# A change to a kernel

A Trainium2 kernel in Tile. Each change is traced through the code before it is run; then its result is given, and at the end why.

## The inputs

From the reference program:

~~~python
D_MODEL = 1024
BATCH = 1
SEQ = 512
DEPTH = 1
H_A = 8
DK_A = 64
DV_A = 64
W_A = H_A * DV_A
CONV_K = 4
CHUNK = 64
H_B = 8
DH_B = 64
W_B = H_B * DH_B
HI = 8
DI = 64
TOPK_MAX = 256
Q_BLOCK = 128
ROT_DIM = DH_B // 4
ROPE_THETA = 500000.0
D_FF = 2816
PLE_DIM = 256
EPS = 1e-6
MIX_SIZES = (W_A, W_A, W_A, W_A, H_A, H_A,
             W_B, W_B, W_B, HI * DI, DI, HI,
             D_MODEL, D_MODEL)
MIX_COLS = sum(MIX_SIZES)
kernel_name = "hybrid_gdn_dsa_macaron_layer"
_drawn_inputs = setup_inputs
def setup_inputs(seed: int = 0) -> dict:
    key = jax.random.key(seed)
    ks = iter(jax.random.split(key, 40))
    f32 = jnp.float32
    L, D = DEPTH, D_MODEL
    def nrm(shape, fan_in):
        return jax.random.normal(next(ks), shape, f32) * (fan_in ** -0.5)
    def gain(shape):
        return 1.0 + 0.02 * jax.random.normal(next(ks), shape, f32)
    x = jax.random.normal(next(ks), (BATCH, SEQ, D), f32)
    p = jax.random.normal(next(ks), (DEPTH, BATCH, SEQ, PLE_DIM), f32)
    a_log = jnp.log(jax.random.uniform(next(ks), (L, H_A), f32, 1.0, 16.0))
    dt = jnp.exp(jax.random.uniform(next(ks), (L, H_A), f32, math.log(0.001), math.log(0.1)))
    dt_bias = dt + jnp.log(-jnp.expm1(-dt))
    return {
        "x": x,
        "p": p,
        "ffn1_norm_pre": gain((L, D)),
        "ffn1_norm_post": gain((L, D)),
        "ffn1_w_in": nrm((L, D, 2 * D_FF), D),
        "ffn1_w_out": nrm((L, D_FF, D), D_FF),
        "mix_norm_pre": gain((L, D)),
        "mix_norm_post": gain((L, D)),
        "mix_w_in": nrm((L, D, MIX_COLS), D),
        "conv_w": nrm((L, CONV_K, 3 * W_A), CONV_K),
        "a_log": a_log,
        "dt_bias": dt_bias,
        "dn_norm_g": gain((L, DV_A)),
        "idx_k_norm_g": gain((L, DI)),
        "w_br_a": nrm((L, W_A, D), W_A),
        "w_br_b": nrm((L, W_B, D), W_B),
        "mix_w_out": nrm((L, D, D), D),
        "ffn2_norm_pre": gain((L, D)),
        "ffn2_norm_post": gain((L, D)),
        "ffn2_w_in": nrm((L, D, 2 * D_FF), D),
        "ffn2_w_out": nrm((L, D_FF, D), D_FF),
        "ple_norm_pre": gain((L, D)),
        "ple_norm_post": gain((L, D)),
        "ple_w_gate": nrm((L, D, D), D),
        "ple_w_proj": nrm((L, PLE_DIM, D), PLE_DIM),
    }
def setup_inputs(seed=0):
    import zlib
    import numpy as np
    out = dict(_drawn_inputs(seed))
    spreads = {}
    factors = {'ffn1_norm_post': 3.006,
     'mix_norm_post': 4.682,
     'dn_norm_g': 16.342,
     'idx_k_norm_g': 30.776,
     'ffn2_norm_pre': 22.813,
     'ffn2_norm_post': 35.961,
     'ple_norm_pre': 32.154,
     'ple_norm_post': 23.688}
    for name, (base, spread) in spreads.items():
        noise = np.random.default_rng([zlib.crc32(name.encode()), seed]).standard_normal(out[name].shape)
        drawn = base * np.exp(spread * noise) if base else spread * noise
        out[name] = __import__('jax').numpy.asarray(drawn.astype(out[name].dtype))
    for name, factor in factors.items():
        out[name] = (out[name] * factor).astype(out[name].dtype)
    return out
~~~

## The kernel

This version passes the check below. Parts that the changes do not touch are left out, as marked.

~~~python
from contextlib import ExitStack
import concourse.bass as bass
import concourse.tile as tile
from concourse import mybir
from concourse._compat import with_exitstack
F32 = mybir.dt.float32
F32R = mybir.dt.float32r
AF = mybir.ActivationFunctionType
ALU = mybir.AluOpType
AX = mybir.AxisListType
PSUM = bass.MemoryType.PSUM
DRAM = bass.MemoryType.DRAM
T = 512
D = 1024
KT = 8
FT = 22
EPS = 1e-6
BIG = 1e30
FILL = -3.3e38
TAKEN = -3.4e38
C_ID, C_TRI, C_CB, C_COS, C_SIN = 0, 128, 256, 384, 416
C_N = 448
P_CONV, P_ALOG, P_DT, P_DN, P_IK = 0, 48, 56, 64, 128
P_N = 192
G_F1, G_MIX, G_F2, G_PLE = 0, 2, 4, 6
@with_exitstack
def layer_kernel(ctx, tc, x, pT, wf1, wo1, wfm, wsm, wtm, wbr, wout, wf2, wo2, wgate, wproj,
                 gains, consts, params, out, dbg=None):
    nc = tc.nc
    V, A, G, PE, SY = nc.vector, nc.scalar, nc.gpsimd, nc.tensor, nc.sync
    cp = ctx.enter_context(tc.tile_pool(name="cp", bufs=1))
    wp = ctx.enter_context(tc.tile_pool(name="wp", bufs=3))
    up = ctx.enter_context(tc.tile_pool(name="up", bufs=1))
    sp = ctx.enter_context(tc.tile_pool(name="sp", bufs=2))
    hp = ctx.enter_context(tc.tile_pool(name="hp", bufs=1))
    dp = ctx.enter_context(tc.tile_pool(name="dp", bufs=1, space=DRAM))
    pp_ = ctx.enter_context(tc.tile_pool(name="psum", bufs=4, space=PSUM))
# ... lines 38 to 40 left out
    def pool(name, side="left"):
        return tc.tile_pool(name=name, bufs=1, reuse_waits="tile", side=side)
    def mmp(name="mm"):
        return pp_.tile([128, 512], F32, name=name, tag="mm")
    def axp(name="ax"):
        return pp_.tile([128, 512], F32, name=name, tag="ax")
    def dump(name, ap):
        if dbg is not None and name in dbg:
            SY.dma_start(dbg[name], ap)
    cst = cp.tile([128, C_N], F32, name="cst")
    prm = cp.tile([128, P_N], F32, name="prm")
    ident = cst[:, C_ID:C_ID + 128]
# ... lines 53 to 56 left out
    ones = cp.tile([128, 128], F32, name="ones")
    V.memset(ones, 1.0)
    mhalf = cp.tile([128, 32], F32, name="mhalf")
    V.memset(mhalf, -0.5)
    def rsqrt(out_, in_, n, inner=None):
        e = mhalf[:, :n]
        if inner:
            e = e.rearrange("p (a b) -> p a b", b=inner)
        G.tensor_tensor(out_, in_, e, op=ALU.pow)
    def gain_row(i):
        return bass.AP(tensor=gains.tensor, offset=gains.offset + i * D, ap=[[0, 128], [1, D]])
    def wchunk(src, n=1024, dst=None):
        raw = wp.tile([128, 1024], F32, name="raw", tag="raw", bufs=2)
        SY.dma_start(raw[:, :n], src)
        if dst is None:
            hi = wp.tile([128, 1024], F32R, name="whi", tag="whi", bufs=3)
            lo = wp.tile([128, 1024], F32R, name="wlo", tag="wlo", bufs=3)
        else:
            hi, lo = dst
        A.copy(hi[:, :n], raw[:, :n])
        V.tensor_sub(lo[:, :n], raw[:, :n], hi[:, :n].bitcast(F32))
        return hi, lo
    def mm3(ps, l, r, start, stop):
        PE.matmul(ps, l[0], r[0], start=start, stop=False)
        PE.matmul(ps, l[0], r[1], start=False, stop=False)
        PE.matmul(ps, l[1], r[0], start=False, stop=stop)
    def cols(pair, a, b):
        return pair[0][:, a:b], pair[1][:, a:b]
    def tr(dst, src, n=128):
        PE.transpose(dst, src, ident[:n, :n])
    SEG = (slice(0, 256), slice(256, 512))
    ALL = slice(0, T)
    def new_u():
        return (up.tile([128, KT, T], F32R, name="uhi"), up.tile([128, KT, T], F32R, name="ulo"))
    def u_at(u, k, n):
        return u[0][:, k, n], u[1][:, k, n]
    def inv_rms(ss, half):
        ms = sp.tile([128, 1], F32, name="ms", bufs=4)
        f = 4.0 if half else 1.0
        V.tensor_scalar(ms, ss, f / D, f * EPS, op0=ALU.mult, op1=ALU.add)
        r = sp.tile([128, 1], F32, name="rinv", bufs=4)
        rsqrt(r, ms, 1)
        return r
    def make_u(tt, h, gn, u, t):
        hs = sp.tile([128, 1], F32, name="hs", bufs=4)
# ... lines 102 to 104 left out
        tk = slice(tt * 128, tt * 128 + 128)
# ... lines 106 to 114 left out
    def out_proj(nj, load, lhs, order1, order2, held, half, ys, gp, finish, evac=None, lead=0):
        sums = [sp.tile([128, 2], F32, name=f"sums{tt}", bufs=1) for tt in range(4)]
        junk = env.tail.tile([128, T], F32, name="junk")
        def part(ps, tt, w, j, start, stop):
            tk = slice(tt * 128, tt * 128 + 128)
            for i in range(2):
                mm3(ps, lhs(2 * j + i, tk), cols(w, i * 512, i * 512 + 512), start and i == 0, stop and i == 1)
        def done(tt, ch, ps):
            c = slice(ch * 512, ch * 512 + 512)
            src = ps
            if evac is not None:
                src = evac(tt, c, ps)
            A.activation(junk, src, AF.Square, accum_out=sums[tt][:, ch:ch + 1])
            V.tensor_tensor(ys[tt][:, c], src, gp[:, c], op=ALU.mult)
        def close(tt):
            ss = sp.tile([128, 1], F32, name="ss", bufs=4)
            V.tensor_tensor(ss, sums[tt][:, 0:1], sums[tt][:, 1:2], op=ALU.add)
            finish(tt, inv_rms(ss, half))
# ... lines 133 to 153 left out
    def start_tiles(tiles, u):
        for si, n in enumerate(SEG):
            for i, (w, r, ev) in enumerate(tiles):
                ps = (mmp if si == 0 else axp)("p0")
                for k in range(KT):
                    mm3(ps[:r, n], cols(w, k * r, (k + 1) * r), u_at(u, k, n), k == 0, k == KT - 1)
                ev(n, ps)
    def sandwich_tail(h, ys, gn, u):
        def finish(tt, r):
            V.scalar_tensor_tensor(h[:, tt, :], ys[tt], r, h[:, tt, :], op0=ALU.mult, op1=ALU.add)
            make_u(tt, h, gn, u, ys[tt])
        return finish
    def start_weights(fp, wf):
        for i in range(4):
            dst = None
            if i >= 2:
                dst = (fp.tile([128, 1024], F32R, name=f"xh{i}", tag=f"hid{10 + 2 * i}"),
                       fp.tile([128, 1024], F32R, name=f"xl{i}", tag=f"hid{11 + 2 * i}"))
            yield wchunk(wf[i], dst=dst)
    def ffn(fp, wf, wo, h, u, gi, gn_i, first):
# ... lines 174 to 176 left out
        def ev(f, part):
            def run(n, ps):
                if part == 0:
                    t = g[f] = sp.tile([128, T], F32, name="gt", tag="t512", bufs=2)
                    A.activation(t[:, n], ps[:, n], AF.Silu)
                else:
                    t = g[f]
                    V.tensor_tensor(t[:, n], ps[:, n], t[:, n], op=ALU.mult)
                    A.copy(hid[f][:, 0, n], t[:, n])
                    V.tensor_sub(hid[f][:, 1, n], t[:, n], hid[f][:, 0, n].bitcast(F32))
            return run
        def hid_tile(f):
            return fp.tile([128, 2, T], F32R, name=f"hid{f}")
# ... lines 190 to 199 left out
        gp = fp.tile([128, D], F32, name="gp")
        gn = fp.tile([128, D], F32, name="gn")
        A.dma_start(gp, gain_row(gi))
        A.dma_start(gn, gain_row(gn_i))
        ys = [fp.tile([128, D], F32, name=f"ys{tt}") for tt in range(4)]
        u2 = new_u()
        def load(ch, j, a):
            dst = None
            if a is not None and a < 3:
                dst = [fp.tile([128, 1024], F32R, name=f"xo{a}{i}", tag=f"hid{2 * a + i}") for i in range(2)]
            return wchunk(wo[ch, j], dst=dst)
# ... lines 211 to 214 left out
    hdram = dp.tile([128, 4, D], F32, name="hdram")
    gd = dp.tile([16, 128, T], F32, name="gd")
    ybd = dp.tile([128, KT, T], F32, name="ybd")
    dgd = dp.tile([4, 32, 32, 32], F32, name="dgd")
    zd = dp.tile([4, 32, 32, 32], F32, name="zd")
    rowd = dp.tile([2, 4, 8, 128], F32, name="rowd")
    h = hp.tile([128, 4, D], F32, name="h", tag="hz")
    with pool("f1") as fp:
        gn = fp.tile([128, D], F32, name="gn")
        xt = [fp.tile([128, D], F32, name=f"ys{i}") for i in range(2)]
        grow = fp.tile([128, D], F32, name="grow", tag="hid20")
# ... lines 226 to 231 left out
        for tt in range(2, 4):
# ... lines 233 to 242 left out
        for tt in range(4):
            make_u(tt, h, gn, u, xt[tt % 2])
        u = ffn(fp, wf1, wo1, h, u, G_F1 + 1, G_MIX, first)
        for tt in range(4):
            SY.dma_start(hdram[:, tt, :], h[:, tt, :])
    dump("h1", hdram)
    with pool("mx") as mx:
        mix_pool = ExitStack()
        mp = mix_pool.enter_context(pool("mixp"))
        sm = mp.tile([128, 4, 88], F32, name="sm")
        def fm_mm(ps, w):
            for k in range(KT):
                mm3(ps, cols(w, k * 128, (k + 1) * 128), u_at(u, k, ALL), k == 0, k == KT - 1)
        def conv_mm(j):
            w = wchunk(wfm[j])
            ps = mmp("pc")
            fm_mm(ps, w)
            y = sp.tile([128, T], F32, name="cy", tag="t512", bufs=2)
            cw = prm[:, P_CONV + 4 * j:P_CONV + 4 * j + 4]
            A.activation(y, ps, AF.Copy, scale=cw[:, 3:4])
            for i in (2, 1, 0):
                d = 3 - i
                V.scalar_tensor_tensor(y[:, d:], ps[:, :T - d], cw[:, i:i + 1], y[:, d:], op0=ALU.mult, op1=ALU.add)
            if j < 8:
                dst = (qT, kT)[j // 4][:, j % 4, :]
            else:
                dst = mx.tile([128, T], F32, name="vfm", tag="gst", bufs=2)
            A.activation(dst, y, AF.Silu)
            return dst
        def conv_tr(j, dst):
            pr = j % 4
            pt = axp("pct")
            for c in range(4):
                tr(pt[:, c * 128:c * 128 + 128], dst[:, c * 128:c * 128 + 128])
            pt = pt.rearrange("p (c h d) -> p c h d", h=2, d=64)
            hs = slice(2 * pr, 2 * pr + 2)
            def by_head(a):
                return a[:, :, hs][:, :, :, None].to_broadcast([128, 4, 2, 64])
            def tok(a):
                return a[:, :, pr * 128:pr * 128 + 128].rearrange("p c (h d) -> p c h d", d=64)
            if j < 8:
                sq = mx.tile([128, T], F32, name="sq", tag="grl", bufs=2).rearrange("p (c h d) -> p c h d", h=2, d=64)
                A.activation(sq, pt, AF.Square)
                V.tensor_reduce((ssq, ssk)[j // 4][:, :, hs], sq, axis=AX.X, op=ALU.add)
            if j >= 8:
                V.tensor_tensor(tok(vbt), pt, by_head(rkb), op=ALU.mult)
            elif j >= 4:
                V.tensor_tensor(tok(kd), pt, by_head(ex[:, 2]), op=ALU.mult)
        def gate_ev(j):
            t = mx.tile([128, T], F32, name="gst", bufs=2)
            def run(n, ps):
                A.activation(t[:, n], ps[:, n], AF.Tanh, scale=0.5)
                if n.stop == T:
                    SY.dma_start(gd[j], t)
            return run
        def gate_tile(j):
            w = wchunk(wfm[12 + j])
            pg = mmp("pg")
            fm_mm(pg, w)
            gate_ev(j)(ALL, pg)
        def gate_load(j):
            t = mx.tile([128, T], F32, name="grl", bufs=2)
            SY.dma_start(t, gd[j])
            return t
        def tm_group(g, evac, after=None):
            for ch in range(2):
                w = [wchunk(wtm[4 * g + 2 * ch + i]) for i in range(2)]
                for tt in range(4):
                    tk = slice(tt * 128, tt * 128 + 128)
                    ps = mmp("ptm")
                    for k in range(KT):
                        c = (k % 4) * 256
                        mm3(ps[:, :256], u_at(u, k, tk), cols(w[k // 4], c, c + 256), k == 0, k == KT - 1)
                    evac(tt, slice(ch * 256, ch * 256 + 256), ps[:, :256])
                    if after is not None:
                        after()
        sx = [mp.tile([128, 2, 1024], F32R, name="sx0", tag="kT"), mp.tile([128, 2, 1024], F32R, name="sx1", tag="kd")]
        sx = [None, None] + [(t[:, 0], t[:, 1]) for t in sx]
        smT = sp.tile([128, T], F32, name="smT", tag="t512", bufs=2)
        start_tiles([(wchunk(wsm, 704, dst=sx[0]), 88, lambda n, ps: A.copy(smT[:88, n], ps[:88, n]))] +
                    [(wchunk(wfm[12 + j], dst=sx[i + 1]), 128, gate_ev(j)) for i, j in enumerate((8, 9, 10))], u)
        kT = mp.tile([128, 4, T], F32, name="kT")
        kd = mp.tile([128, 4, T], F32, name="kd")
        vbt = mp.tile([128, 4, T], F32, name="vbt")
        att_pool, dsa_pool, gdn_pool = ExitStack(), ExitStack(), ExitStack()
        tp = att_pool.enter_context(pool("att", "right"))
        ap = dsa_pool.enter_context(pool("dsa"))
        qT = mp.tile([128, 4, T], F32, name="qT", tag="qT")
        pst = axp("psmt")
        for tt in range(4):
# ... lines 333 to 335 left out
        def rope(x, hd):
            xv = x.rearrange("p t (h d) -> p t h d", d=64)
            a, b = xv[:, :, :, 0:8], xv[:, :, :, 8:16]
            cb = cos[:, :, None, :].to_broadcast([128, 4, hd, 8])
            sb = sin[:, :, None, :].to_broadcast([128, 4, hd, 8])
            t = [ap.tile([128, 4, hd, 8], F32, name=f"rp{i}", tag=f"rp{i}_{hd}", bufs=1) for i in range(4)]
            V.tensor_tensor(t[0], a, cb, op=ALU.mult)
            V.tensor_tensor(t[1], b, sb, op=ALU.mult)
            V.tensor_tensor(t[2], b, cb, op=ALU.mult)
            V.tensor_tensor(t[3], a, sb, op=ALU.mult)
            V.tensor_tensor(a, t[0], t[1], op=ALU.subtract)
            V.tensor_tensor(b, t[2], t[3], op=ALU.add)
        hz = hp.tile([128, 2, 4, T], F32, name="hz")
        qbT, kbT = hz[:, 0], hz[:, 1]
        ki = ap.tile([128, 4, 128], F32, name="ki")
        kiT = ap.tile([128, T], F32, name="kiT")
        wq = ap.tile([128, 4, 8], F32, name="wq")
        V.tensor_scalar(wq, sm[:, :, 80:88], 8.0 ** -0.5, None, op0=ALU.mult)
        ks = sm[:, :, 16:80]
        ksq = ap.tile([128, 4, 64], F32, name="ksq", bufs=1)
        A.activation(ksq, ks, AF.Square)
        kss = sp.tile([128, 4], F32, name="kss", bufs=1)
        V.tensor_reduce(kss, ksq, axis=AX.X, op=ALU.add)
        V.tensor_scalar(kss, kss, 1.0 / 64, EPS, op0=ALU.mult, op1=ALU.add)
        rki = sp.tile([128, 4], F32, name="rki", bufs=1)
# ... lines 361 to 366 left out
        def tm_to_fm(src, dst):
            for pr in range(4):
                pt = axp("ptr")
                for tt in range(4):
                    tr(pt[:, tt * 128:(tt + 1) * 128], src[:, tt, pr * 128:(pr + 1) * 128])
                A.copy(dst[:, pr, :], pt)
        def group_rope(g, f, tag, dst, after=None):
            x = ap.tile([128, 4, T], F32, name=f"tm{g}", tag=tag)
            tm_group(g, lambda tt, c, ps: A.activation(x[:, tt, c], ps, AF.Copy, scale=f), after)
            rope(x, 8)
            tm_to_fm(x, dst)
        qiT = ap.tile([128, 4, T], F32, name="qiT", tag="qi")
        group_rope(0, 0.125, "tmA", qiT)
        pki = axp("pki")
        for tt in range(4):
# ... lines 382 to 384 left out
        for tt in range(1, 4):
            S = 128 * (tt + 1)
            sc = tp.tile([128, S], F32, name=f"sc{tt}")
            for hd in range(8):
# ... lines 389 to 392 left out
                rl = tp.tile([128, T], F32, name="rl", tag="at", bufs=3)
# ... lines 394 to 405 left out
        def drip(n):
            for _ in range(min(n, len(rounds))):
                tt, r = rounds.pop(0)
                sc = works[tt - 1]
                m8 = sp.tile([128, 8], F32, name="m8", bufs=3)
                V.max(m8, sc)
                V.match_replace(sc, m8, sc, TAKEN)
                if r == 15:
                    V.tensor_scalar(sc, sc, TAKEN, BIG, op0=ALU.not_equal, op1=ALU.mult)
        def g32(name):
            return mp.tile([128, 4, 8], F32, name=name)
        def bc64(ap_):
            return ap_[:, :, None].to_broadcast([128, 8, 64])
        def v64(ap_):
            return ap_.rearrange("p (h d) -> p h d", d=64)
        xa, ax_, e, s_, s2, acc, g_, beta = [g32(n) for n in ("xa", "axx", "ee", "ss", "s2", "sacc", "gg", "beta")]
# ... lines 422 to 424 left out
        V.tensor_scalar(s_, e, 2.0, None, op0=ALU.add)
        V.reciprocal(s_, s_)
        V.tensor_tensor(s_, s_, e, op=ALU.mult)
        V.tensor_tensor(s2, s_, s_, op=ALU.mult)
# ... lines 429 to 432 left out
        V.scalar_tensor_tensor(acc, acc, 2.0, s_, op0=ALU.mult, op1=ALU.mult)
        V.scalar_tensor_tensor(acc, xa, 0.0, acc, op0=ALU.max, op1=ALU.add)
        eal = mp.tile([128, 8], F32, name="eal")
        A.activation(eal, prm[:, P_ALOG:P_ALOG + 8], AF.Exp)
        V.scalar_tensor_tensor(g_, acc, -1.0, eal[:, None, :].to_broadcast([128, 4, 8]),
                               op0=ALU.mult, op1=ALU.mult)
        A.activation(beta, sm[:, :, 8:16], AF.Exp, scale=-1.0)
        V.tensor_scalar(beta, beta, 1.0, None, op0=ALU.add)
        V.reciprocal(beta, beta)
        pgc = axp("pgc")
        PE.matmul(pgc[:, 0:32], tri, g_.rearrange("p a b -> p (a b)"), start=True, stop=True)
        PE.matmul(pgc[:, 32:64], ones, g_.rearrange("p a b -> p (a b)"), start=True, stop=True)
        gcs = mp.tile([128, 3, 4, 8], F32, name="gcs")
        A.copy(gcs[:, 0], pgc[:, 0:32].rearrange("p (a b) -> p a b", b=8))
        A.copy(gcs[:, 1], pgc[:, 32:64].rearrange("p (a b) -> p a b", b=8))
        V.tensor_tensor(gcs[:, 2], gcs[:, 1], gcs[:, 0], op=ALU.subtract)
        ex = mp.tile([128, 3, 4, 8], F32, name="ex")
        A.activation(ex, gcs, AF.Exp)
        ngc = g32("ngc")
        V.tensor_scalar(ngc, gcs[:, 0], -1.0, None, op0=ALU.mult)
        dump("gg", g_)
        group_rope(1, -0.125, "tmC", qbT, lambda: drip(1))
        group_rope(2, 1.0, "tmA", kbT, lambda: drip(1))
        vb = tp.tile([128, 4, T], F32, name="vb")
        tm_group(3, lambda tt, c, ps: A.activation(vb[:, tt, c], ps, AF.Copy), lambda: drip(1))
        dsa_pool.close()
        for j in range(11, 14):
            gate_tile(j)
            drip(4)
        ssq, ssk, rq, rk, s8, s82, rkb, sbt = [g32(n) for n in ("ssq", "ssk", "rq", "rk", "s8", "s82", "rkb", "sbt")]
        rows = mp.tile([128, 2, 4, 8], F32, name="rows")
        late = []
        for j in list(range(4, 8)) + list(range(4)) + list(range(8, 12)):
            drip(1)
            late.append((j, conv_mm(j)))
            if j != 4:
                conv_tr(*late.pop(0))
            if j == 0:
                V.tensor_scalar(ssk, ssk, EPS, None, op0=ALU.add)
                rsqrt(rk, ssk, 32, 8)
            if j == 2:
                tc.keep_in_program_order(V.tensor_tensor(rkb, rk, beta, op=ALU.mult))
                V.tensor_copy(rows[:, 0], gcs[:, 0])
                V.tensor_tensor(rows[:, 1], rkb, rk, op=ALU.mult)
                V.scalar_tensor_tensor(sbt, rows[:, 1], -1.0, ex[:, 0], op0=ALU.mult, op1=ALU.mult)
            if j == 8:
                V.tensor_scalar(ssq, ssq, EPS, None, op0=ALU.add)
                rsqrt(rq, ssq, 32, 8)
            if j == 10:
                tc.keep_in_program_order(V.tensor_scalar(s8, rq, 0.125, None, op0=ALU.mult))
                V.tensor_tensor(s82, s8, s8, op=ALU.mult)
        drip(99)
        for j in range(14, 16):
            gate_tile(j)
        prow = axp("prow")
        tr(prow[:64, 0:128], rows.rearrange("p s a b -> p (s a b)"))
        rowT = mp.tile([128, 128], F32, name="rowT")
        A.copy(rowT[:64], prow[:64, 0:128])
        SY.dma_start(rowd.rearrange("s a b t -> (s a b) t"), rowT[:64])
        gp = gdn_pool.enter_context(pool("gdn"))
        BT = gp.tile([128, 32, 128], F32, name="BT")
        KQs = gp.tile([128, 32, 128], F32, name="KQs")
        def chunk_blocks():
            for c in range(4):
                tk = slice(c * 128, c * 128 + 128)
                us = slice(8 * c, 8 * c + 8)
                kbr = mx.tile([128, 4, 128], F32, name="kbr", tag="grl", bufs=2)
                for hh in range(2):
                    SY.dma_start(kbr[64 * hh:64 * hh + 64], rowd[1, c, hh::2][None].to_broadcast([64, 4, 128]))
                V.tensor_tensor(kbr, kT[:, :, tk], kbr, op=ALU.mult)
                for h4 in range(2):
                    DT = sp.tile([128, 4, 128], F32, name="DT", tag="t512", bufs=2)
                    SY.dma_start(DT, rowd[0, c, 4 * h4:4 * h4 + 4][None].to_broadcast([128, 4, 128]))
                    G.affine_select(DT, DT, pattern=[[0, 4], [1, 128]], compare_op=ALU.is_ge, fill=-BIG,
                                    base=0, channel_multiplier=-1)
                    V.tensor_tensor(DT, DT, gcs[:, 0, c, 4 * h4:4 * h4 + 4][:, :, None].to_broadcast([128, 4, 128]),
                                    op=ALU.subtract)
                    A.activation(DT, DT, AF.Exp)
                    pA = [mmp("pA") for _ in range(2)]
                    for i2 in range(2):
                        pr = 2 * h4 + i2
                        for hh in range(2):
                            hb = slice(64 * hh, 64 * hh + 64)
                            PE.matmul(pA[hh][:, i2 * 128:i2 * 128 + 128], kT[hb, pr, tk], kbr[hb, pr, :],
                                      start=True, stop=True)
                            PE.matmul(pA[hh][:, 256 + i2 * 128:384 + i2 * 128], kT[hb, pr, tk], qT[hb, pr, tk],
                                      start=True, stop=True)
                    for hh in range(2):
                        u0 = 8 * c + 4 * h4 + hh
                        d2 = DT[:, hh::2, :]
                        for dst, o in ((BT, 0), (KQs, 256)):
                            V.tensor_tensor(dst[:, u0:u0 + 3:2, :], pA[hh][:, o:o + 256].rearrange("p (a b) -> p a b", b=128),
                                            d2, op=ALU.mult)
                    yield
                for b in range(4):
                    bs = slice(32 * b, 32 * b + 32)
                    SY.dma_start(dgd[b, us].rearrange("u j i -> j u i"), BT[bs, us, bs])
        blocks = chunk_blocks()
        ob_hi = mx.tile([128, 4, T], F32R, name="ob_hi", tag="oa")
        ob_lo = mx.tile([128, 4, T], F32R, name="ob_lo", tag="ol")
        units = [(tt, 2 * p + i) for p in range(4) for tt in (3, 0, 2, 1) for i in range(2)]
        ats, pts, pos = {}, {}, {}
        def att_soft(i):
            tt, hd = units[i]
            S = 128 * (tt + 1)
            b, pr = 64 * (hd % 2), hd // 2
            pa = axp("pat")
            PE.matmul(pa[:, :S], qbT[b:b + 64, pr, tt * 128:tt * 128 + 128], kbT[b:b + 64, pr, :S],
                      start=True, stop=True)
            at = tp.tile([128, T], F32, name="at", bufs=3)
            nm = sp.tile([128, 1], F32, name="nm", bufs=4)
            V.tensor_tensor_reduce(at[:, :S], pa[:, :S], bias[tt], 1.0, BIG, ALU.add, ALU.min, nm)
            sm1 = sp.tile([128, 1], F32, name="sm1", bufs=4)
            A.activation(at[:, :S], at[:, :S], AF.Exp, bias=nm, scale=-1.0, accum_out=sm1)
            rs = sp.tile([128, 1], F32, name="rs", bufs=4)
            V.reciprocal(rs, sm1)
            dg = tp.tile([128, 128], F32, name="dg", bufs=3)
            V.tensor_scalar(dg, ident, rs, None, op0=ALU.mult)
            ats[i] = at, dg
        def att_tr(i):
            tt, hd = units[i]
            S = 128 * (tt + 1)
            at, dg = ats.pop(i)
            ppt = axp("ppt")
            for s_ in range(tt + 1):
                PE.matmul(ppt[:, s_ * 128:(s_ + 1) * 128], at[:, s_ * 128:(s_ + 1) * 128], dg, start=True, stop=True)
            pt = tp.tile([128, T], F32, name="pt", bufs=2)
            (A.copy if hd % 4 else V.tensor_copy)(pt[:, :S], ppt[:, :S])
            pts[i] = pt
        def att_pv(i):
            tt, hd = units[i]
            tk = slice(tt * 128, tt * 128 + 128)
            b, pr = 64 * (hd % 2), hd // 2
            if hd % 2 == 0:
                pos[0] = mmp("pob")
            po, pt = pos[0], pts.pop(i)
            for s_ in range(tt + 1):
                PE.matmul(po[b:b + 64, 0:128], vb[:, s_, hd * 64:(hd + 1) * 64],
                          pt[:, s_ * 128:(s_ + 1) * 128], start=s_ == 0, stop=s_ == tt)
            if hd % 2 == 1:
                A.activation(ob_hi[:, pr, tk], po[:, 0:128], AF.Copy, scale=0.5)
                V.scalar_tensor_tensor(ob_lo[:, pr, tk], po[:, 0:128], 0.5, ob_hi[:, pr, tk].bitcast(F32),
                                       op0=ALU.mult, op1=ALU.subtract)
        for i in range(len(units) + 3):
            if i < len(units):
                att_soft(i)
            if i >= 4 and i % 3 == 1:
                next(blocks, None)
            if i == 1:
                conv_tr(*late.pop())
            if 0 <= i - 2 < len(units):
                att_tr(i - 2)
            if 0 <= i - 3 < len(units):
                att_pv(i - 3)
        dump("obT", ob_hi.bitcast(F32))
        for _ in blocks:
            pass
        att_pool.close()
        gp2 = gdn_pool.enter_context(pool("gdn2", "right"))
        def g2(name, shape=(128, T)):
            return gp2.tile(list(shape), F32, name=name, tag="g2", bufs=8)
        def g4(name, shape=(128, 32, 32)):
            return gp2.tile(list(shape), F32, name=name, tag="g4", bufs=2)
        hz = hp.tile([128, 4, 32, 32], F32, name="hz2", tag="hz")
        Dg, Zt = hz[:, 0], hz[:, 1]
        SY.dma_start(Dg, dgd.rearrange("b u j i -> (b u) j i"))
        V.memset(Zt, 0.0)
        V.memset(Zt.rearrange("p a b -> p (a b)")[:, 0:1024:33], 1.0)
        ztmp = gp2.tile([128, 256], F32, name="ztmp")
        for j in range(31):
            n, m = j + 1, 31 - j
            tv = ztmp[:, 0:n * m].rearrange("p (a b) -> p a b", b=m)
            V.tensor_tensor(tv, Zt[:, 0:n, j:j + 1].to_broadcast([128, n, m]),
                            Dg[:, j:j + 1, j + 1:32].to_broadcast([128, n, m]), op=ALU.mult)
            V.tensor_tensor(Zt[:, 0:n, j + 1:32], Zt[:, 0:n, j + 1:32], tv, op=ALU.subtract)
        for m2 in range(4):
            wb = wchunk(wbr[m2])
            for mi in range(2):
                m = 2 * m2 + mi
                py = mmp("pyb")
                for k in range(4):
                    c = mi * 512 + k * 128
                    mm3(py, cols(wb, c, c + 128), (ob_hi[:, k, :], ob_lo[:, k, :]), k == 0, k == 3)
                t = gate_load(8 + m)
                y = mx.tile([128, T], F32, name="yb", tag="gst", bufs=2)
                V.scalar_tensor_tensor(y, t, 1.0, py, op0=ALU.add, op1=ALU.mult)
                SY.dma_start(ybd[:, m, :], y)
        oah = mx.tile([128, 4, 4, 128], F32R, name="oah", tag="oa")
        zst = mx.tile([128, 4, T], F32, name="zst", tag="ol")
        zs = [zst[:, tt] for tt in range(4)]
        oaT = zst.rearrange("p c (k t) -> p c k t", t=128)
        tm_group(4, lambda tt, c_, ps: A.activation(zs[tt][:, c_], ps, AF.Silu))
        for tt in range(4):
            G.tensor_tensor(v64(zs[tt]), v64(zs[tt]),
                            prm[:, None, P_DN:P_DN + 64].to_broadcast([128, 8, 64]), op=ALU.mult)
        SY.dma_start(zd.rearrange("b u c i -> (b u) c i"), Zt)
        Z = hp.tile([128, 32, 128], F32, name="Z", tag="hz")
        G.memset(Z, 0.0)
        ZC = g4("ZC")
        for b in range(4):
            SY.dma_start(ZC[32 * b:32 * b + 32], zd[b].rearrange("u c i -> c u i"))
        for b in range(4):
            bs = slice(32 * b, 32 * b + 32)
            SY.dma_start(Z[bs, :, bs], zd[b].rearrange("u c i -> c u i"))
        XC = g4("XC")
        V.transpose(XC.rearrange("p a b -> p (a b)"), ZC.rearrange("p a b -> p (a b)"))
        Sb = [sp.tile([128, 4, 128], F32, name=f"S{i}", tag="t512", bufs=2) for i in range(2)]
# ... lines 640 to 642 left out
        def levels(c):
            us = slice(8 * c, 8 * c + 8)
            pw = axp("pw")
            for i in range(8):
                u_ = 8 * c + i
                for p0 in (0, 64):
                    PE.matmul(pw[p0 + 32:p0 + 64, i * 32:i * 32 + 32], BT[p0:p0 + 32, u_, p0 + 32:p0 + 64],
                              XC[p0:p0 + 32, u_, :], start=True, stop=True, tile_position=(p0, p0 + 32))
            yield
            WN = g2("WN", (128, 2, 8, 32))
            W, NX = WN[:, 0], WN[:, 1]
            for p0 in (32, 96):
                A.copy(W[p0:p0 + 32], pw[p0:p0 + 32, 0:256].rearrange("p (a b) -> p a b", b=32))
            pdx = axp("pdx")
            for i in range(8):
                u_ = 8 * c + i
                for p0 in (32, 96):
                    PE.matmul(pdx[p0:p0 + 32, i * 32:i * 32 + 32], ZC[p0:p0 + 32, u_, :], W[p0:p0 + 32, i, :],
                              start=True, stop=True, tile_position=(p0, p0))
            yield
            XW = g2("XW", (128, 8, 64))
            X11 = XW[0:64]
            V.memset(X11[0:32, :, 32:64], 0.0)
            V.tensor_copy(X11[0:32, :, 0:32], XC[0:32, us, :])
            V.tensor_copy(X11[32:64, :, 32:64], XC[32:64, us, :])
            V.tensor_scalar(X11[32:64, :, 0:32], pdx[32:64, 0:256].rearrange("p (a b) -> p a b", b=32), -1.0, None, op0=ALU.mult)
# ... lines 669 to 684 left out
        def chain(c):
            tk = slice(c * 128, c * 128 + 128)
            S0, S1 = Sb[c % 2], Sb[(c + 1) % 2]
            KQ = KQs[:, 8 * c:8 * c + 8]
# ... lines 689 to 735 left out
            fa = sp.tile([128, 8], F32, name="fa", bufs=2)
# ... lines 737 to 741 left out
        def finish_b(c):
            o, fa = os_[c]
            tc.keep_in_program_order(V.tensor_tensor(fa, fa, s8[:, c, :], op=ALU.mult))
            V.tensor_tensor(v64(o), v64(o), bc64(fa), op=ALU.mult)
            V.tensor_tensor(o, o, zs[c], op=ALU.mult)
        def finish_c(c):
            o, _ = os_[c]
            pot = axp("pot")
            for pr in range(4):
                t = PE.transpose(pot[:, pr * 128:pr * 128 + 128], o[:, pr * 128:pr * 128 + 128], ident)
                if pr == 0:
                    tc.keep_in_program_order(t)
            pot = pot.rearrange("p (a b) -> p a b", b=128)
            A.activation(oah[:, c], pot, AF.Copy, scale=0.5)
            V.tensor_scalar(oaT[:, c], pot, 0.5, None, op0=ALU.mult)
        steps = [levels(c) for c in range(4)]
        for _ in range(4):
# ... lines 759 to 772 left out
        with pool("tail") as tl:
            env.tail = tl
            mgh = tl.tile([128, KT, T], F32R, name="mgh")
            mgl = tl.tile([128, KT, T], F32R, name="mgl")
            gpt = tl.tile([128, D], F32, name="gp")
            gnt = tl.tile([128, D], F32, name="gn")
            ys = [tl.tile([128, D], F32, name=f"ys{tt}") for tt in range(2)]
            oal = tl.tile([128, 4, 4, 128], F32R, name="oal")
            ys += [tl.tile([128, D], F32, name=f"ys{tt}") for tt in range(2, 4)]
            for c in range(4):
                V.tensor_sub(oal[:, c], oaT[:, c], oah[:, c].bitcast(F32))
            h = hp.tile([128, 4, D], F32, name="h2", tag="hz")
            for tt in range(4):
                SY.dma_start(h[:, tt, :], hdram[:, tt, :])
            for m2 in range(4):
                wb = wchunk(wbr[4 + m2])
                for mi in range(2):
# ... lines 790 to 795 left out
                    ybm = mx.tile([128, T], F32, name="ybm", tag="gst", bufs=2)
# ... lines 797 to 805 left out
            xo = {0: [tl.tile([128, 1024], F32R, name=f"xo{i}") for i in range(2)],
                  1: [tl.tile([128, 1024], F32R, name=f"xp{i}") for i in range(2)]}
# ... lines 808 to 815 left out
    with pool("pl") as pp:
        env.tail = pp
        wg = [(pp.tile([128, 1024], F32R, name=f"wgh{i}"), pp.tile([128, 1024], F32R, name=f"wgl{i}"))
              for i in range(7)]
        pt_ = [t.rearrange("p (k t) -> p k t", t=T) for t in wchunk(pT)]
        gp = pp.tile([128, D], F32, name="gp")
        A.dma_start(gp, gain_row(G_PLE + 1))
        proj = [pp.tile([128, D], F32, name=f"pj{tt}") for tt in range(4)]
        ys = [pp.tile([128, D], F32, name=f"ys{tt}") for tt in range(4)]
# ... lines 825 to 832 left out
        def load(ch, j, a):
            return wchunk(wgate[ch, j], dst=wg[1 + j] if ch == 0 else wg[3 + j] if j >= 2 else None)
        def sig_mul(tt, c, ps):
            A.activation(ys[tt][:, c], ps, AF.Tanh, scale=0.5)
            V.scalar_tensor_tensor(proj[tt][:, c], ys[tt][:, c], 1.0, proj[tt][:, c], op0=ALU.add, op1=ALU.mult)
            return proj[tt][:, c]
        def finish(tt, r):
            for c in (slice(0, 512), slice(512, 1024)):
                V.scalar_tensor_tensor(h[:, tt, c], ys[tt][:, c], r, h[:, tt, c], op0=ALU.mult, op1=ALU.add)
                SY.dma_start(out[tt][:, c], h[:, tt, c])
        out_proj(4, load, lambda k, tk: u_at(u, k, tk), list(range(4)), list(range(4)), 4, False, ys, gp, finish,
                 evac=sig_mul, lead=2)
_G = ["ffn1_norm_pre", "ffn1_norm_post", "mix_norm_pre", "mix_norm_post",
      "ffn2_norm_pre", "ffn2_norm_post", "ple_norm_pre", "ple_norm_post"]
_ARGS = ["x", "pT", "wf1", "wo1", "wfm", "wsm", "wtm", "wbr", "wout", "wf2", "wo2", "wgate", "wproj",
# ... lines 848 to 856 left out
    def fm(w):
        k, n = w.shape
        return w.reshape(k // 128, 128, n // 128, 128).transpose(2, 1, 0, 3).reshape(n // 128, 128, k)
    def ffn_in(w):
        g, u = fm(w[:, :2816]), fm(w[:, 2816:])
        return np.stack([g, u], axis=1).reshape(44, 128, 1024)
    out = {}
    def tm(w):
        k, n = w.shape
        return w.reshape(k // 256, 2, 128, 2, 512).transpose(3, 0, 2, 1, 4).reshape(2, k // 256, 128, 1024)
# ... lines 867 to 883 left out
    pr = np.zeros((128, P_N), np.float32)
# ... lines 885 to 898 left out
    for at, f in ((C_COS, np.cos), (C_SIN, np.sin)):
# ... lines 900 to 902 left out
def kernel(**inputs):
    import numpy as np
    import concourse.bacc as bacc
    from concourse.bass_utils import run_bass_kernel_spmd
    nc = bacc.Bacc("TRN2", target_bir_lowering=False, num_devices=1)
    arrays = _layout(**inputs)
    args = [nc.dram_tensor(n, arrays[n].shape, F32, kind="ExternalInput").ap() for n in _ARGS]
    args.append(nc.dram_tensor("out", (4, 128, 1024), F32, kind="ExternalOutput").ap())
    with tile.TileContext(nc, schedule_with_timeline_sim=True) as tc:
        layer_kernel(tc, *args)
    r = run_bass_kernel_spmd(nc, [arrays], core_ids=[0])
    return np.asarray(r.results[0]["out"]).reshape(1, 512, 1024)
~~~

## The check

Each version is built for the chip and then run in the instruction-level simulator with its race detector on. The run must end, and the outputs must be finite and agree with the reference within bounds. A version can fail by a data race, a semaphore race, a deadlock, NaN or inf, wrong values, a read of memory that it has not written, or a refusal by the build. The simulator fills memory that was never written with NaN and refuses most reads of bytes that still belong to an earlier tile. Tile gives a tile its slot at its first write; tiles of one tag take their slots in the order in which the code first writes them, while other ready work may be reordered; a deadlock over slots is found when the kernel is built. The race detector takes semaphore waits and drains, with what follows from them, as order. Queue order serves between TensorE's matmuls and transposes, except in the row-tile case below; on another engine it does not order a compute instruction's write after an earlier compute instruction's read, whatever the distance. It also counts as data races, when nothing orders them, two engines on one PSUM bank and 32-partition quadrant, reads included; two matmuls from different row tiles of one tiling mode into one bank and quadrant; and two Pool instructions in which different Q7 cores both read or both write the same 16 partitions, the cores being counted from each operand's start partition. A wait on an engine's compute instruction covers its earlier compute instructions. Most reads of SBUF or PSUM bytes last written under another tensor's name are refused, padding included.

## Change 1, to the kernel above

~~~diff
--- before.py
+++ after.py
@@ -461,34 +461,6 @@
             drip(4)
         ssq, ssk, rq, rk, s8, s82, rkb, sbt = [g32(n) for n in ("ssq", "ssk", "rq", "rk", "s8", "s82", "rkb", "sbt")]
         rows = mp.tile([128, 2, 4, 8], F32, name="rows")
-        late = []
-        for j in list(range(4, 8)) + list(range(4)) + list(range(8, 12)):
-            drip(1)
-            late.append((j, conv_mm(j)))
-            if j != 4:
-                conv_tr(*late.pop(0))
-            if j == 0:
-                V.tensor_scalar(ssk, ssk, EPS, None, op0=ALU.add)
-                rsqrt(rk, ssk, 32, 8)
-            if j == 2:
-                tc.keep_in_program_order(V.tensor_tensor(rkb, rk, beta, op=ALU.mult))
-                V.tensor_copy(rows[:, 0], gcs[:, 0])
-                V.tensor_tensor(rows[:, 1], rkb, rk, op=ALU.mult)
-                V.scalar_tensor_tensor(sbt, rows[:, 1], -1.0, ex[:, 0], op0=ALU.mult, op1=ALU.mult)
-            if j == 8:
-                V.tensor_scalar(ssq, ssq, EPS, None, op0=ALU.add)
-                rsqrt(rq, ssq, 32, 8)
-            if j == 10:
-                tc.keep_in_program_order(V.tensor_scalar(s8, rq, 0.125, None, op0=ALU.mult))
-                V.tensor_tensor(s82, s8, s8, op=ALU.mult)
-        drip(99)
-        for j in range(14, 16):
-            gate_tile(j)
-        prow = axp("prow")
-        tr(prow[:64, 0:128], rows.rearrange("p s a b -> p (s a b)"))
-        rowT = mp.tile([128, 128], F32, name="rowT")
-        A.copy(rowT[:64], prow[:64, 0:128])
-        SY.dma_start(rowd.rearrange("s a b t -> (s a b) t"), rowT[:64])
         gp = gdn_pool.enter_context(pool("gdn"))
         BT = gp.tile([128, 32, 128], F32, name="BT")
         KQs = gp.tile([128, 32, 128], F32, name="KQs")
@@ -501,7 +473,7 @@
                     SY.dma_start(kbr[64 * hh:64 * hh + 64], rowd[1, c, hh::2][None].to_broadcast([64, 4, 128]))
                 V.tensor_tensor(kbr, kT[:, :, tk], kbr, op=ALU.mult)
                 for h4 in range(2):
-                    DT = sp.tile([128, 4, 128], F32, name="DT", tag="t512", bufs=2)
+                    DT = tp.tile([128, 4, 128], F32, name="DT", tag="at", bufs=3)
                     SY.dma_start(DT, rowd[0, c, 4 * h4:4 * h4 + 4][None].to_broadcast([128, 4, 128]))
                     G.affine_select(DT, DT, pattern=[[0, 4], [1, 128]], compare_op=ALU.is_ge, fill=-BIG,
                                     base=0, channel_multiplier=-1)
@@ -528,10 +500,41 @@
                     bs = slice(32 * b, 32 * b + 32)
                     SY.dma_start(dgd[b, us].rearrange("u j i -> j u i"), BT[bs, us, bs])
         blocks = chunk_blocks()
-        ob_hi = mx.tile([128, 4, T], F32R, name="ob_hi", tag="oa")
-        ob_lo = mx.tile([128, 4, T], F32R, name="ob_lo", tag="ol")
+        ztmp = gp.tile([128, 256], F32, name="ztmp")
+        late = []
+        for j in list(range(4, 8)) + list(range(4)) + list(range(8, 12)):
+            drip(1)
+            late.append((j, conv_mm(j)))
+            if j != 4:
+                conv_tr(*late.pop(0))
+            if j == 0:
+                V.tensor_scalar(ssk, ssk, EPS, None, op0=ALU.add)
+                rsqrt(rk, ssk, 32, 8)
+            if j == 2:
+                tc.keep_in_program_order(V.tensor_tensor(rkb, rk, beta, op=ALU.mult))
+                V.tensor_copy(rows[:, 0], gcs[:, 0])
+                V.tensor_tensor(rows[:, 1], rkb, rk, op=ALU.mult)
+                V.scalar_tensor_tensor(sbt, rows[:, 1], -1.0, ex[:, 0], op0=ALU.mult, op1=ALU.mult)
+                prow = axp("prow")
+                tr(prow[:64, 0:128], rows.rearrange("p s a b -> p (s a b)"))
+                rowT = mp.tile([128, 128], F32, name="rowT")
+                A.copy(rowT[:64], prow[:64, 0:128])
+                SY.dma_start(rowd.rearrange("s a b t -> (s a b) t"), rowT[:64])
+            if j >= 9:
+                next(blocks)
+            if j == 8:
+                V.tensor_scalar(ssq, ssq, EPS, None, op0=ALU.add)
+                rsqrt(rq, ssq, 32, 8)
+            if j == 10:
+                tc.keep_in_program_order(V.tensor_scalar(s8, rq, 0.125, None, op0=ALU.mult))
+                V.tensor_tensor(s82, s8, s8, op=ALU.mult)
+        drip(99)
+        for j in range(14, 16):
+            gate_tile(j)
+            next(blocks)
+        obt = mx.tile([128, 4, T], F32, name="obt", tag="oa")
         units = [(tt, 2 * p + i) for p in range(4) for tt in (3, 0, 2, 1) for i in range(2)]
-        ats, pts, pos = {}, {}, {}
+        ats, pts, pos, rss = {}, {}, {}, {}
         def att_soft(i):
             tt, hd = units[i]
             S = 128 * (tt + 1)
@@ -544,67 +547,80 @@
             V.tensor_tensor_reduce(at[:, :S], pa[:, :S], bias[tt], 1.0, BIG, ALU.add, ALU.min, nm)
             sm1 = sp.tile([128, 1], F32, name="sm1", bufs=4)
             A.activation(at[:, :S], at[:, :S], AF.Exp, bias=nm, scale=-1.0, accum_out=sm1)
-            rs = sp.tile([128, 1], F32, name="rs", bufs=4)
+            rs = sp.tile([128, 1], F32, name="rs", bufs=6)
             V.reciprocal(rs, sm1)
-            dg = tp.tile([128, 128], F32, name="dg", bufs=3)
-            V.tensor_scalar(dg, ident, rs, None, op0=ALU.mult)
-            ats[i] = at, dg
+            ats[i] = at
+            rss[i] = rs
         def att_tr(i):
             tt, hd = units[i]
             S = 128 * (tt + 1)
-            at, dg = ats.pop(i)
+            at = ats.pop(i)
             ppt = axp("ppt")
             for s_ in range(tt + 1):
-                PE.matmul(ppt[:, s_ * 128:(s_ + 1) * 128], at[:, s_ * 128:(s_ + 1) * 128], dg, start=True, stop=True)
+                tr(ppt[:, s_ * 128:(s_ + 1) * 128], at[:, s_ * 128:(s_ + 1) * 128])
             pt = tp.tile([128, T], F32, name="pt", bufs=2)
             (A.copy if hd % 4 else V.tensor_copy)(pt[:, :S], ppt[:, :S])
             pts[i] = pt
         def att_pv(i):
             tt, hd = units[i]
-            tk = slice(tt * 128, tt * 128 + 128)
-            b, pr = 64 * (hd % 2), hd // 2
             if hd % 2 == 0:
                 pos[0] = mmp("pob")
             po, pt = pos[0], pts.pop(i)
+            c = slice(64 * (hd % 2), 64 * (hd % 2) + 64)
             for s_ in range(tt + 1):
-                PE.matmul(po[b:b + 64, 0:128], vb[:, s_, hd * 64:(hd + 1) * 64],
-                          pt[:, s_ * 128:(s_ + 1) * 128], start=s_ == 0, stop=s_ == tt)
-            if hd % 2 == 1:
-                A.activation(ob_hi[:, pr, tk], po[:, 0:128], AF.Copy, scale=0.5)
-                V.scalar_tensor_tensor(ob_lo[:, pr, tk], po[:, 0:128], 0.5, ob_hi[:, pr, tk].bitcast(F32),
-                                       op0=ALU.mult, op1=ALU.subtract)
+                PE.matmul(po[:, c], pt[:, s_ * 128:(s_ + 1) * 128], vb[:, s_, hd * 64:(hd + 1) * 64],
+                          start=s_ == 0, stop=s_ == tt)
+            A.activation(obt[:, tt, hd * 64:hd * 64 + 64], po[:, c], AF.Copy, scale=rss.pop(i))
+        def solve():
+            dz = mx.tile([128, 2, 32, 32], F32, name="dz", tag="ol")
+            Dg, Zt = dz[:, 0], dz[:, 1]
+            SY.dma_start(Dg, dgd.rearrange("b u j i -> (b u) j i"))
+            V.memset(Zt, 0.0)
+            V.memset(Zt.rearrange("p a b -> p (a b)")[:, 0:1024:33], 1.0)
+            for j in range(31):
+                n, m = j + 1, 31 - j
+                tv = ztmp[:, 0:n * m].rearrange("p (a b) -> p a b", b=m)
+                V.tensor_tensor(tv, Zt[:, 0:n, j:j + 1].to_broadcast([128, n, m]),
+                                Dg[:, j:j + 1, j + 1:32].to_broadcast([128, n, m]), op=ALU.mult)
+                V.tensor_tensor(Zt[:, 0:n, j + 1:32], Zt[:, 0:n, j + 1:32], tv, op=ALU.subtract)
+            SY.dma_start(zd.rearrange("b u c i -> (b u) c i"), Zt)
+            ZC, XC, Z = Dg, Zt, BT
+            for b in range(4):
+                SY.dma_start(ZC[32 * b:32 * b + 32], zd[b].rearrange("u c i -> c u i"))
+            for b in range(4):
+                bs = slice(32 * b, 32 * b + 32)
+                SY.dma_start(Z[bs, :, bs], zd[b].rearrange("u c i -> c u i"))
+            V.transpose(XC.rearrange("p a b -> p (a b)"), ZC.rearrange("p a b -> p (a b)"))
+            return ZC, XC, Z
         for i in range(len(units) + 3):
             if i < len(units):
                 att_soft(i)
-            if i >= 4 and i % 3 == 1:
+            if i in (2, 4, 6):
                 next(blocks, None)
+            if i == 7:
+                for _ in blocks:
+                    pass
+                ZC, XC, Z = solve()
             if i == 1:
                 conv_tr(*late.pop())
             if 0 <= i - 2 < len(units):
                 att_tr(i - 2)
             if 0 <= i - 3 < len(units):
                 att_pv(i - 3)
-        dump("obT", ob_hi.bitcast(F32))
-        for _ in blocks:
-            pass
+        ob = hp.tile([128, 2, 4, T], F32R, name="ob", tag="hz")
+        ob_hi, ob_lo = ob[:, 0], ob[:, 1]
+        for tt in range(4):
+            tk = slice(tt * 128, tt * 128 + 128)
+            pt = axp("pobt")
+            for pr in range(4):
+                tr(pt[:, pr * 128:pr * 128 + 128], obt[:, tt, pr * 128:pr * 128 + 128])
+            pt = pt.rearrange("p (a b) -> p a b", b=128)
+            A.activation(ob_hi[:, :, tk], pt, AF.Copy, scale=0.5)
+            V.scalar_tensor_tensor(ob_lo[:, :, tk], pt, 0.5, ob_hi[:, :, tk].bitcast(F32), op0=ALU.mult, op1=ALU.subtract)
         att_pool.close()
         gp2 = gdn_pool.enter_context(pool("gdn2", "right"))
         def g2(name, shape=(128, T)):
             return gp2.tile(list(shape), F32, name=name, tag="g2", bufs=8)
-        def g4(name, shape=(128, 32, 32)):
-            return gp2.tile(list(shape), F32, name=name, tag="g4", bufs=2)
-        hz = hp.tile([128, 4, 32, 32], F32, name="hz2", tag="hz")
-        Dg, Zt = hz[:, 0], hz[:, 1]
-        SY.dma_start(Dg, dgd.rearrange("b u j i -> (b u) j i"))
-        V.memset(Zt, 0.0)
-        V.memset(Zt.rearrange("p a b -> p (a b)")[:, 0:1024:33], 1.0)
-        ztmp = gp2.tile([128, 256], F32, name="ztmp")
-        for j in range(31):
-            n, m = j + 1, 31 - j
-            tv = ztmp[:, 0:n * m].rearrange("p (a b) -> p a b", b=m)
-            V.tensor_tensor(tv, Zt[:, 0:n, j:j + 1].to_broadcast([128, n, m]),
-                            Dg[:, j:j + 1, j + 1:32].to_broadcast([128, n, m]), op=ALU.mult)
-            V.tensor_tensor(Zt[:, 0:n, j + 1:32], Zt[:, 0:n, j + 1:32], tv, op=ALU.subtract)
         for m2 in range(4):
             wb = wchunk(wbr[m2])
             for mi in range(2):
@@ -618,24 +634,13 @@
                 V.scalar_tensor_tensor(y, t, 1.0, py, op0=ALU.add, op1=ALU.mult)
                 SY.dma_start(ybd[:, m, :], y)
         oah = mx.tile([128, 4, 4, 128], F32R, name="oah", tag="oa")
-        zst = mx.tile([128, 4, T], F32, name="zst", tag="ol")
-        zs = [zst[:, tt] for tt in range(4)]
-        oaT = zst.rearrange("p c (k t) -> p c k t", t=128)
+        zo = hp.tile([128, 2, 4, T], F32, name="zo", tag="hz")
+        zs = [zo[:, 0, tt] for tt in range(4)]
+        oaT = zo[:, 1].rearrange("p c (k t) -> p c k t", t=128)
         tm_group(4, lambda tt, c_, ps: A.activation(zs[tt][:, c_], ps, AF.Silu))
         for tt in range(4):
             G.tensor_tensor(v64(zs[tt]), v64(zs[tt]),
                             prm[:, None, P_DN:P_DN + 64].to_broadcast([128, 8, 64]), op=ALU.mult)
-        SY.dma_start(zd.rearrange("b u c i -> (b u) c i"), Zt)
-        Z = hp.tile([128, 32, 128], F32, name="Z", tag="hz")
-        G.memset(Z, 0.0)
-        ZC = g4("ZC")
-        for b in range(4):
-            SY.dma_start(ZC[32 * b:32 * b + 32], zd[b].rearrange("u c i -> c u i"))
-        for b in range(4):
-            bs = slice(32 * b, 32 * b + 32)
-            SY.dma_start(Z[bs, :, bs], zd[b].rearrange("u c i -> c u i"))
-        XC = g4("XC")
-        V.transpose(XC.rearrange("p a b -> p (a b)"), ZC.rearrange("p a b -> p (a b)"))
         Sb = [sp.tile([128, 4, 128], F32, name=f"S{i}", tag="t512", bufs=2) for i in range(2)]
         for t in Sb:
             G.memset(t, 0.0)
~~~

### Trace

1. The hunks in order.
- Hunk 1 removes the conv loop, `drip(99)`, gate tiles 14 and 15, and the `prow`/`rowT`/`rowd` lines from before `gp`.
- Hunk 2 moves `DT` from `sp` tag `t512` (2) to `tp` tag `at` (3).
- Hunk 3 puts `ztmp` in `gp`, re-adds the conv loop after `chunk_blocks()`, writes `rowd` at j == 2, adds `next(blocks)` at j >= 9 and per gate tile, and adds `obt` (mx, `oa`) and `rss`.
- Hunk 4: `rs` gets 6 buffers and `dg` goes. `att_tr` uses transposes, `att_pv` writes `[query, channel]` and scales by `rs`. `solve()` uses `dz` (mx, `ol`) with `ZC, XC, Z = Dg, Zt, BT`. `ob` is in `hp` tag `hz`; the old solve and tag `g4` go.
- Hunk 5: `zst` becomes `zo` (hp, `hz`); the old `Z`, `ZC`, `XC` go.

2. Trip count of the generator. It yields once per (c, h4), so 8 times. Calls: j = 9, 10, 11 give 3, gate tiles 14 and 15 give 2, i = 2, 4, 6 give 3, total 8. The five calls without a default cannot raise StopIteration. At i = 7 the `for _ in blocks` resumes after the eighth yield and issues the c = 3 `dgd` stores. `solve()` therefore reads a full `dgd`.

3. Are the inputs of the first block ready at j = 9? The order is 4..7, 0..3, 8..11, with `conv_tr` one behind. At j == 0 `conv_tr(7)` has run, so `ssk` is complete and `rk` follows. At j == 2 `rkb` and both halves of `rows` are written, then `tr`, `A.copy(rowT[:64])` and the `rowd` store. `kT` is complete after j = 7 and `qT` after j = 3, both before 9. `rowd` is a tile, so its read waits for its write. `rowT` is made in `mp` with `gp` open above it; `g32` tiles were likewise made in `mp` with `dsa` open. Closed.

4. Tags shared during the conv loop. `kbr` uses `grl` (2) with `sq`. The last `sq` is in `conv_tr(3)` at j = 8, before the first `kbr`; then one `kbr` per c. `gst`: vfm10, vfm11, gate 14, gate 15. Gate 14 takes vfm10's slot and gate 15 takes gate 14's after its store, while vfm11 stays until i = 1; blocks take no `gst`. The `keep_in_program_order` on `s8` at j == 10 now follows block work on VectorE, which needs only `DT`, `pA` and `gcs`, none derived from `s8`. No cycle.

5. Does `DT` in tag `at` deadlock with `at` (3 slots)? First-write order: at0, at1, at2, DTa, at3, at4, DTb, at5, at6, DTc, at7. At i = 2 all three slots hold at0, at1, at2, and DTa comes in the code before `att_tr(0)`, which frees at0. So DTa must wait for later code. `att_tr(0)` needs at0, an `ax` bank and `pt`. The `ax` order is pat2, ppt0; pat2 is emptied into at2, which has a slot. `pA` is in `mm`, not `ax`. Nothing in `att_tr(0)` needs DTa, so it is ready work and frees the slot.
At i = 3, at3 follows DTa; at1 is freed by `att_tr(1)`, or DTa by its own products. Pat3 may hold one `ax` bank while at3 waits, leaving others for ppt1.
At i = 4, DTb waits on `att_tr(2)`; its copy needs pt0 freed by `att_pv(0)`, which needs `pob`. The `mm` order is pAa, pAa, pob, pAb, pAb, so pob precedes the waiting pair; with pAb, pAb and the old pob live, the next pob still has a fourth bank. At i = 6 the pattern repeats. No cycle.

6. `rs`: written in `att_soft(i)`, read in `att_pv(i)` at trip i + 3. Four are live at most, of 6. As an ACTIVATE scale it is a [128,1] per-partition operand, which the Trainium skill's ScalarE page allows, and Copy with a pointer scale already occurs in `conv_mm`. Partitions are now queries, matching the row sums. Closed.

7. Shapes in `att_pv`: lhsT is `pt` [128 keys, 128 queries], rhs is `vb` [128 keys, 64], out is `po[:, c]` [128, 64]. Even and odd heads now share bank and all quadrants. Can the odd head's `start=True` clear the even head's bits mid-group? The PSUM page says it clears the whole bank in those quadrants. The even group's 1 to 4 matmuls all depend on the same `pt` and `vb`, are ready together, and come earlier in the code; the odd ones wait for a later `pt`. After the group closes only data matters, and clearing bits leaves data. The ScalarE read of columns 0:64 against PE writes to 64:128 is a two-engine same-bank pair within one tensor, which Tile serializes.

8. `obt`: 32 units cover tt 0..3 and heads 0..7, 64 columns each, so all 4 × 512 columns are written. The final transposes turn `obt[:, tt, pr*128..]` into channel-by-token, and 128 pr + p matches the old head pair layout (head 2·pr on partitions 0..63). Factor 0.5 is kept on both parts. `V.scalar_tensor_tensor` has one PSUM input, legal, and depends on `ob_hi`, so it follows ScalarE's read of that bank.

9. Tag `hz` order: h, hz (`qbT`/`kbT`), ob, zo, h2. `ob` is first written after the last `qbT`/`kbT` read; `zo` in `tm_group(4)` after the `wbr` products read `ob`; `h2` after `oal` is formed from `oaT`. Each is 16384 bytes. Tag `oa`: `obt` is read by the transposes before `oah` is written. Tag `ol`: only `dz`, 8192 bytes.

10. `solve()`. `Dg` is loaded, `Zt` built with `ztmp` (n·m peaks at 16·16 = 256, its size). `Zt` goes to `zd`, `ZC` overwrites `Dg` after the last read of it, and `V.transpose` writes `Zt` after the store and reload. These are overlapping accesses to one tile, so dependency tracking orders them. All 4 × 32 partitions of `ZC` are written.

11. `Z = BT` with no zero fill: what lies outside the diagonal blocks? `affine_select` keeps i − p >= 0 and otherwise fills −1e30; Exp gives 0, so `BT` is 0 below the diagonal, where finite `pA` is multiplied by 0. `Zt` updates `Zt[0:n, j+1:32]`, also upper. The lower blocks of `Z` are therefore zero as before. All 32 units are written: u0 and u0 + 2 for hh = 0, 1 in each h4. The names match too, since it is the same tensor.

12. Upper off-diagonal blocks of `Z` used to start at zero and now start as B. A true inverse has nonzero upper blocks, so `levels` must store there. The printed part reads `BT[p0:p0+32, u_, p0+32:p0+64]` in its first products, before a result for that block can exist. The diagonal store touches only `[bs, :, bs]`, after the `dgd` loads. Lines 669 to 684 and much of `chain` are left out, so a later read of an overwritten B block cannot be excluded; the algebra needs each B block only before its own replacement.

13. Space. In the attention phase `gp` gains 1024 bytes, `tp` loses `dg` at 3 × 512 = 1536, and `rs` gains two small slots (64 bytes if padded to 32 each). Net is below the old total. In the later phase `gp2` loses 8192 for `g4` plus 1024 for `ztmp`. It fits.

14. Neighbours. Removing `G.memset(Z)` leaves no reader without a writer, by step 11. `DT` keeps its DMA, Pool, VectorE, ScalarE chain on one tile, ordered by Tile. The `pA` row tiles at partitions 0 and 64 still go to separate banks.

15. Weighing. No fault was found. The riskiest new access is the reuse of `BT` as `Z`, closed by `fill=-BIG` with Exp for the lower part and only by the algebra for the unseen stores. Next is `DT` in tag `at`, closed by `att_tr(0)` being independent of it. The forecast is a pass.

Verdict before the run: it passes the check (chance of passing: 83 in 100).

### Result

The version passed the check.

## Why change 1 passed

A near version produced NaN or inf:

~~~text
NonfiniteError: dgd_84 has 32768 nan elements, 25%
~~~

From that version to this one:

~~~diff
--- before.py
+++ after.py
@@ -599,4 +599,6 @@
                 next(blocks, None)
             if i == 7:
+                for _ in blocks:
+                    pass
                 ZC, XC, Z = solve()
             if i == 1:
~~~

It holds because every `dgd` store is issued before `solve()` loads `dgd`. The generator yields once per (c, h4), 8 times. The calls are three at j = 9, 10, 11, two with gate tiles 14 and 15, and three at `if i in (2, 4, 6):`, also 8. The eighth leaves it suspended at c = 3, h4 = 1, before `SY.dma_start(dgd[b, us]...)` for c = 3. At i == 7 the lines `for _ in blocks:` and `pass` resume it a ninth time, and only then does `SY.dma_start(Dg, dgd...)` run.

The near version differs only in lacking those two lines. `dgd` has 4 x 32 x 32 x 32 = 131072 elements, and c = 3 owns 8 of the 32 units in each of the four blocks: 4 x 8 x 32 x 32 = 32768, exactly the 25% the message reports as nan in `dgd_84`.

The rule comes from the code and the check's memory fill: Tile orders a read after writes already traced, and here it adds no wait for stores not traced when the load is written. In the old kernel `for _ in blocks` stood before the `Dg` load, but the `next(blocks, None)` calls at `i >= 4 and i % 3 == 1`, 11 in all, had already exhausted the generator.

The trace in hindsight. The forecast was right. Step 2 decided it: 8 yields, 8 calls, and the drain at i = 7 issuing the c = 3 stores; the near version's 32768 nan elements confirm that count. No step's conclusion is false, but step 4's list is short: the VectorE block work also multiplies `kT` by `kbr`, which comes from `rowd` and not from `s8`, so its conclusion stands. The pass settles step 5's doubt about `DT` in tag `at` (the build found no slot cycle). Step 12 rested on left-out lines of `levels` and `chain`; the passing values show no replaced B block was needed afterwards. Behaviour on a chip is not run.

To carry over. When a generator's stores follow its last yield and a reader of them is moved earlier, count yields against `next` calls and check that one further resume stands before the reader.
